# A change to a kernel

A Trainium2 kernel in Tile. Each change is traced through the code before it is run; then its result is given, and at the end why.

## The inputs

From the reference program:

~~~python
D_MODEL = 1024
BATCH = 1
SEQ = 1024
DEPTH = 1
PLE_DIM = 256
D_FF = 2816
SSM_GROUP_CH = 16
SSM_GROUPS = 32
D_SSM = SSM_GROUPS * SSM_GROUP_CH
SSM_STATE = 64
GMLP_HEADS = 8
GMLP_HEAD_DIM = 64
D_GMLP = GMLP_HEADS * GMLP_HEAD_DIM
CHUNK = 128
D_IN = D_SSM + 2 * D_GMLP + 2 * D_MODEL
LN_EPS = 1e-5
DEEPNORM_ALPHA = (2.0 * DEPTH) ** 0.25
DEEPNORM_BETA = (8.0 * DEPTH) ** -0.25
kernel_name = "hybrid_s5_gmlp_macaron_deepnorm"
_first_inputs = setup_inputs
_narrow_inputs = setup_inputs
~~~

The reference program's inputs, by name, type and shape:

~~~text
x: float32 [1, 1024, 1024]
p: float32 [1, 1, 1024, 256]
ffn1_w_in: float32 [1, 1024, 5632]
ffn1_w_out: float32 [1, 2816, 1024]
ln1_g: float32 [1, 1024]
ln1_b: float32 [1, 1024]
mix_w_in: float32 [1, 1024, 3584]
ssm_lambda_re: float32 [1, 32, 64]
ssm_lambda_im: float32 [1, 32, 64]
ssm_log_dt: float32 [1, 32]
ssm_b_re: float32 [1, 32, 64, 16]
ssm_b_im: float32 [1, 32, 64, 16]
ssm_c_re: float32 [1, 32, 16, 64]
ssm_c_im: float32 [1, 32, 16, 64]
ssm_d: float32 [1, 512]
ssm_glu_w: float32 [1, 512, 512]
ssm_glu_b: float32 [1, 512]
gmlp_ln_g: float32 [1, 512]
gmlp_ln_b: float32 [1, 512]
gmlp_w_s: float32 [1, 8, 128, 128]
gmlp_b_s: float32 [1, 8, 128]
up_a: float32 [1, 512, 1024]
up_b: float32 [1, 512, 1024]
mix_w_out: float32 [1, 1024, 1024]
ln2_g: float32 [1, 1024]
ln2_b: float32 [1, 1024]
ffn2_w_in: float32 [1, 1024, 5632]
ffn2_w_out: float32 [1, 2816, 1024]
ln3_g: float32 [1, 1024]
ln3_b: float32 [1, 1024]
ple_w_proj: float32 [1, 256, 1024]
ple_w_gate: float32 [1, 1024, 1024]
~~~

## The kernel

This version passes the check below. Parts that the changes do not touch are left out, as marked.

~~~python
import math
from contextlib import ExitStack
import concourse.bass as bass
import concourse.tile as tile
from concourse import mybir
from concourse.masks import make_identity
from concourse._compat import with_exitstack
F32 = mybir.dt.float32
F32R = mybir.dt.float32r
I32 = mybir.dt.int32
AF = mybir.ActivationFunctionType
ALU = mybir.AluOpType
PSUM = bass.MemoryType.PSUM
DRAM = bass.MemoryType.DRAM
P = 128
T = 1024
D = 1024
NT = T // P
KD = D // P
FF = 2816
NF = FF // P
HT = T // 2
# ... lines 23 to 34 left out
WBUFS = 5
RAWBUFS = 3
AHEAD = 3
XC = ("B11", "B21", "B22", "T1", "T2", "T3", "T4")
SWEEPS = ((0, 1, 2), (3, 4, 5), (6, 7))
PSWEEPS = ((0, 4, 1), (5, 2, 6), (3, 7))
LN_US = 13.0
MAGIC = 12582912.0
@with_exitstack
def hybrid_layer(ctx, tc, t, out):
    nc = tc.nc
    DVE, ACT, POOL, PE = nc.vector, nc.scalar, nc.gpsimd, nc.tensor
    def pool(name, bufs=1, side="left", **kw):
        return tc.tile_pool(name=name, bufs=bufs, side=side, **kw)
    const = ctx.enter_context(pool("const"))
    wraw_p = ctx.enter_context(pool("wraw", RAWBUFS))
    wsp_p = ctx.enter_context(pool("wsp", WBUFS))
    ps = ctx.enter_context(tc.tile_pool(name="ps", bufs=6, space=PSUM))
    pst = ctx.enter_context(tc.tile_pool(name="pst", bufs=2, space=PSUM))
    dram = ctx.enter_context(tc.tile_pool(name="dram", bufs=1, space=DRAM))
    def bank(name):
        return ps.tile([P, 512], F32, name=name, tag="mm")
    def tbank(name):
        return pst.tile([P, 512], F32, name=name, tag="tr")
    def split(hi, lo, src):
        ACT.copy(out=hi, in_=src)
        DVE.tensor_sub(out=lo, in0=src, in1=hi.bitcast(F32))
    pe_us = [0.0]
    put_off = []
    def defer(us, key, fn):
        put_off.append((pe_us[0] + us, key, fn))
# ... lines 66 to 77 left out
    def need(*keys):
        run_due(lambda e: e[1] in keys)
    jobs, job_at = [], {}
    made = {}
    def add_job(key, kind, raws):
        job_at[key] = len(jobs)
# ... lines 84 to 93 left out
    def ffn_jobs(nm, w_in, w_out, sweeps):
        for f in range(NF):
            add_job((nm, "h", f), "pair", [[(0, 1024, cols(w_in, f * P, P))], [(0, 1024, cols(w_in, FF + f * P, P))]])
        out_jobs(nm, w_out, NF, sweeps)
    def out_jobs(nm, w_out, n, sweeps):
        for si in range(len(sweeps)):
            for f in range(n):
                add_job((nm, "o", si, f), "out", [[(0, 1024, w_out[f * P:(f + 1) * P, :])]])
    ffn_jobs("f1", w1i, w1o, SWEEPS)
    for nm, c0 in (("zv", 2 * DS), ("za", 0), ("zu", DS)):
        for q in range(4):
            add_unit((nm, q), [(0, 1024, wm[q * 256:(q + 1) * 256, c0:c0 + 512].rearrange("(k p) c -> p k c", p=P))])
    for m in range(KD):
        for nm, c0 in (("ga", 3 * DS), ("gb", 3 * DS + D)):
# ... lines 108 to 113 left out
    ffn_jobs("f2", w2i, w2o, SWEEPS)
# ... lines 115 to 119 left out
    loads = [(ji, pieces) for ji, (_, _, raws) in enumerate(jobs) for pieces in raws]
    first_load = {}
    for li, (ji, _) in enumerate(loads):
        first_load.setdefault(ji, li)
    loaded, g_loaded = [], {}
    phase = {}
    def load_raws(upto):
        while len(loaded) <= min(upto, len(loads) - 1):
            i = len(loaded)
            ji, pieces = loads[i]
            raw = wraw_p.tile([P, 1024], F32, name=f"wr{i}", tag="raw")
            for o, n, src in pieces:
                dst = raw[:, o:o + n]
                if len(src.shape) == 3:
                    dst = dst.rearrange("p (k c) -> p k c", c=src.shape[2])
                nc.sync.dma_start(out=dst, in_=src)
            loaded.append(raw)
    def load_g(ji):
        key, kind, _ = jobs[ji]
        if kind == "out" and ji not in g_loaded and key[0] in phase:
            nm, _, si, f = key
            tts = phase[nm]["sweeps"][si]
            g = phase[nm]["graw"].tile([P, 3 * P], F32, name=f"gr_{nm}_{si}_{f}", tag="graw")
            i = 0
            while i < len(tts):
                n = 1
                while i + n < len(tts) and tts[i + n] == tts[i] + n:
                    n += 1
                nc.sync.dma_start(out=g[:, i * P:(i + n) * P], in_=phase[nm]["g_d"][f, :, tts[i] * P:(tts[i] + n) * P])
                i += n
            g_loaded[ji] = g
    n_made = [0]
    def make_jobs(upto):
        while n_made[0] <= min(upto, len(jobs) - 1):
            i = n_made[0]
            key, kind, raws = jobs[i]
            if kind == "pair" and "pair" not in phase or kind == "out" and key[0] not in phase:
                return
            li = first_load[i]
            load_raws(li + len(raws) - 1)
            if kind == "pair":
                made[key] = make_pair(i, loaded[li], loaded[li + 1])
            else:
                hi = wsp_p.tile([P, 1024], F32R, name=f"wh{i}", tag="hi")
                lo = wsp_p.tile([P, 1024], F32R, name=f"wl{i}", tag="lo")
                split(hi, lo, loaded[li])
                made[key] = (hi, lo)
                if kind == "out":
                    load_g(i)
                    g, ph = g_loaded.pop(i), phase[key[0]]
                    gh = ph["ghl"].tile([P, 3 * P], F32R, name=f"gh{i}", tag="gh")
                    gl = ph["ghl"].tile([P, 3 * P], F32R, name=f"gl{i}", tag="gl")
                    n = len(ph["sweeps"][key[2]]) * P
                    split(gh[:, :n], gl[:, :n], g[:, :n])
                    made[key] += (gh, gl)
            n_made[0] += 1
            upto_l = li + len(raws) - 1 + RAWBUFS
            while len(loaded) <= min(upto_l, len(loads) - 1):
                load_raws(len(loaded))
                load_g(loads[len(loaded) - 1][0])
    def make_pair(i, rg, ru):
        sp_, sm = phase["pair"]
        s12 = sp_.tile([P, 1024], F32, name=f"s12_{i}", tag="s")
        s34 = sp_.tile([P, 1024], F32, name=f"s34_{i}", tag="s")
        a11, a12, a21, a22 = rg[:, :512], rg[:, 512:], ru[:, :512], ru[:, 512:]
        s1, s2, s3, s4 = s12[:, :512], s12[:, 512:], s34[:, :512], s34[:, 512:]
        big = lambda nm: (wsp_p.tile([P, 1024], F32R, name=f"wh{nm}{i}", tag="hi"),
                          wsp_p.tile([P, 1024], F32R, name=f"wl{nm}{i}", tag="lo"))
        b1 = big("a")
        split(*b1, rg)
        DVE.tensor_tensor(out=s1, in0=a21, in1=a22, op=ALU.add)
        DVE.tensor_tensor(out=s2, in0=s1, in1=a11, op=ALU.subtract)
        b2 = big("s")
        split(*b2, s12)
        DVE.tensor_tensor(out=s3, in0=a11, in1=a21, op=ALU.subtract)
        DVE.tensor_tensor(out=s4, in0=a12, in1=s2, op=ALU.subtract)
        b3 = big("t")
        split(*b3, s34)
        b4 = (sm.tile([P, 512], F32R, name=f"wh4_{i}", tag="h4"), sm.tile([P, 512], F32R, name=f"wl4_{i}", tag="l4"))
        split(*b4, a22)
        v = lambda a, o: a[:, o:o + 512].rearrange("p (k c) -> p k c", c=P)
        two = lambda b, o: (v(b[0], o), v(b[1], o))
        return {"A11": two(b1, 0), "A12": two(b1, 512), "S1": two(b2, 0), "S2": two(b2, 512),
                "S3": two(b3, 0), "S4": two(b3, 512), "A22": two(b4, 0)}
    def take(key, ahead):
        make_jobs(job_at[key] + ahead)
        return made.pop(key)
    def unit(key, inner):
        hi, lo = take(key, AHEAD)
        v = lambda a: a.rearrange("p (k c) -> p k c", c=inner)
        return v(hi), v(lo)
    ident = const.tile([P, P], F32, name="ident")
    make_identity(nc, ident)
    def load_ln(p, g, b, n, nm):
# ... lines 214 to 216 left out
        for i, (w, v) in enumerate(((gt, g), (bt, b))):
            nc.gpsimd.dma_start(out=w, in_=v[0].partition_broadcast(P))
            if n == D:
# ... lines 220 to 222 left out
    small = ctx.enter_context(pool("small", 3))
    def normalize(y, n, nm):
        nst = n // 512
        st = small.tile([P, 2, 6], F32, name=f"st_{nm}", tag="st")
        for i in range(nst):
            DVE.bn_stats(out=st[:, i, :], in_=y[:, i * 512:(i + 1) * 512])
        mv = small.tile([P, 2], F32, name=f"mv_{nm}", tag="mv")
        DVE.bn_aggr(out=mv, in_=st[:, :nst, :].rearrange("p a b -> p (a b)"))
        r = small.tile([P, 4], F32, name=f"rs_{nm}", tag="rs")
        h, rv, w = r[:, 0:1], r[:, 1:2], r[:, 2:3]
        DVE.tensor_scalar(out=h, in0=mv[:, 1:2], scalar1=EPS, scalar2=0.5, op0=ALU.add, op1=ALU.mult)
        DVE.tensor_scalar(out=rv.bitcast(I32), in0=h.bitcast(I32), scalar1=-0.5,
                          scalar2=float(0x5F3759DF - (1 << 22) - (1 << 31)), op0=ALU.mult, op1=ALU.add)
        for _ in range(3):
            DVE.scalar_tensor_tensor(out=w, in0=rv, scalar=h, in1=rv, op0=ALU.mult, op1=ALU.mult)
            DVE.scalar_tensor_tensor(out=rv, in0=w, scalar=-1.5, in1=rv, op0=ALU.add, op1=ALU.mult)
        DVE.tensor_scalar(out=y, in0=y, scalar1=mv[:, 0:1], scalar2=rv, op0=ALU.subtract, op1=ALU.mult)
    def to_T(src, xh, xl, tt, nm, tmp=None, gbT=None, qs=(0, 1)):
        for q in qs:
            tb = tbank(f"xt_{nm}_{tt}_{q}")
            for i in range(4):
                k = 4 * q + i
                PE.transpose(tb[:, i * P:(i + 1) * P], src[:, k * P:(k + 1) * P], ident)
            if gbT is not None:
                xf = tmp.tile([P, 512], F32, name=f"xf_{nm}_{tt}_{q}", tag="sg")
                for i in range(4):
                    k = 4 * q + i
                    ACT.activation(out=xf[:, i * P:(i + 1) * P], in_=tb[:, i * P:(i + 1) * P], func=AF.Identity,
                                   scale=gbT[:, 0, k:k + 1], bias=gbT[:, 1, k:k + 1])
                tb = xf
            split(xh[:, 4 * q:4 * q + 4, tt * P:(tt + 1) * P], xl[:, 4 * q:4 * q + 4, tt * P:(tt + 1) * P],
                  tb.rearrange("p (k c) -> p k c", c=P))
    halves = {}
    def to_blocks(src, xc, tt, nm, tmp, gbT=None, qs=(0, 1)):
        j, h = tt % 4, tt // 4
        for q in qs:
            tb = tbank(f"xt_{nm}_{tt}_{q}")
            for i in range(4):
                k = 4 * q + i
                PE.transpose(tb[:, i * P:(i + 1) * P], src[:, k * P:(k + 1) * P], ident)
            if q == 0:
                halves[nm, tt] = tmp.tile([P, 1024], F32, name=f"xr_{nm}_{tt}", tag="s")
            xr = halves[nm, tt][:, q * 512:(q + 1) * 512]
            if gbT is None:
                ACT.copy(out=xr, in_=tb)
            else:
                for i in range(4):
                    k = 4 * q + i
                    ACT.activation(out=xr[:, i * P:(i + 1) * P], in_=tb[:, i * P:(i + 1) * P], func=AF.Identity,
                                   scale=gbT[:, 0, k:k + 1], bias=gbT[:, 1, k:k + 1])
            def put(name, x):
                cs = slice(j * P, (j + 1) * P)
                split(xc[name][0][:, :, cs], xc[name][1][:, :, cs], x.rearrange("p (k c) -> p k c", c=P))
            if (h, q) != (1, 0):
                put(("B11", "B21", None, "B22")[2 * h + q], xr)
        if 1 not in qs or h == 0:
            return
        x11, x12, x21, x22 = (halves[nm, j + 4 * h_][:, q_ * 512:(q_ + 1) * 512] for q_ in range(2) for h_ in range(2))
        sub = lambda o, a, b: DVE.tensor_tensor(out=o, in0=a, in1=b, op=ALU.subtract)
        sub(x11, x12, x11)
        put("T1", x11)
        sub(x12, x22, x12)
        sub(x22, x22, x11)
        put("T2", x22)
# ... lines 287 to 299 stand in the diff
            PE.matmul(idle[:, 0:P], lhsT=ident, rhs=ident, start=True, stop=True)
    def mm3(acc, a, b, start, stop):
        (ah, al), (bh, bl) = a, b
        PE.matmul(acc, lhsT=ah, rhs=bh, start=start, stop=False)
        PE.matmul(acc, lhsT=ah, rhs=bl, start=False, stop=False)
        PE.matmul(acc, lhsT=al, rhs=bh, start=False, stop=stop)
        pe_us[0] += 3 * 0.216 * bh.shape[-1] / 512
    def three(acc, terms):
        n = len(terms)
        for i, (a, b) in enumerate(terms):
# ... lines 310 to 313 left out
    def snake(accs, n, lhs, rhs, done):
# ... lines 315 to 318 left out
        for q in order:
            for i, acc in enumerate(accs):
# ... lines 321 to 326 left out
    def prod(acc, cs, a, b, start, stop):
        for k in range(HK):
            tick()
            (ah, al), (bh, bl) = (x[:, k, :] for x in a), (x[:, k, cs] for x in b)
            for i, (p, q) in enumerate(((ah, bh), (ah, bl), (al, bh))):
                PE.matmul(acc[:, cs], lhsT=p, rhs=q, start=start and k == 0 and i == 0, stop=stop and k == HK - 1 and i == 2,
                          skip_group_check=True)
            pe_us[0] += 3 * 0.233 * bh.shape[-1] / 512
# ... lines 335 to 343 stand in the diff
            need(*[("x", 4 * h + j) for j in range(cs.start // P, cs.stop // P) for h in range(2)])
            p = lambda acc, a, b, start, stop: prod(acc, cs, w[a], xc[b], start, stop)
            p(b1, "A11", "B11", True, False)
            ACT.copy(out=s1, in_=b1[:, cs])
            p(b3, "S1", "T1", True, False)
            ACT.copy(out=s5, in_=b3[:, cs])
            p(b1, "S2", "T2", False, False)
            ACT.copy(out=s2, in_=b1[:, cs])
            p(b2, "A12", "B21", True, True)
            DVE.tensor_tensor(out=s1, in0=s1, in1=b2[:, cs], op=ALU.add)
            ACT.activation(out=s1, in_=s1, func=AF.Silu)
            p(b1, "S3", "T3", False, False)
            ACT.copy(out=s3, in_=b1[:, cs])
            p(b3, "S4", "B22", False, True)
            DVE.tensor_tensor(out=s2, in0=s2, in1=b3[:, cs], op=ALU.add)
            ACT.activation(out=s2, in_=s2, func=AF.Silu)
            DVE.tensor_tensor(out=s3, in0=s3, in1=s5, op=ALU.add)
            p(b1, "A22", "T4", False, True)
            DVE.scalar_tensor_tensor(out=s1, in0=s1, scalar=0.5, in1=b1[:, cs], op0=ALU.mult, op1=ALU.mult)
            DVE.scalar_tensor_tensor(out=s2, in0=s2, scalar=0.5, in1=s3, op0=ALU.mult, op1=ALU.mult)
# ... lines 364 to 373 stand in the diff
            ops = {}
            tail = 2
            def products(f, i, tt):
                wh, wl, gh, gl = ops[f]
                c = slice(i * P, (i + 1) * P)
                for dh in range(2):
                    ds_ = slice(dh * 512, (dh + 1) * 512)
                    mm3(po[tt, dh], (gh[:, c], gl[:, c]), (wh[:, ds_], wl[:, ds_]), f == 0, f == n - 1)
            ys = {}
            for f in range(n - tail):
                ops[f] = take((nm, "o", si, f), AHEAD)
                for i, tt in enumerate(tts):
                    tick()
                    products(f, i, tt)
# ... lines 388 to 397 stand in the diff
                    products(f, i, tt)
                y = ys[tt]
                for dh in range(2):
                    ds_ = slice(dh * 512, (dh + 1) * 512)
# ... lines 402 to 411 stand in the diff
    x_v = t["x"][0].rearrange("(n p) d -> n p d", p=P)
    g1_d = dram.tile([NF, P, T], F32, name="g1_d")
    g2_d = dram.tile([NF, P, T], F32, name="g2_d")
    mix_d = dram.tile([KD, P, T], F32, name="mix_d")
    x1_d = dram.tile([NT, P, D], F32, name="x1_d")
# ... lines 417 to 444 stand in the diff
    xt_p = xt_stack.enter_context(pool("xt1", side="right"))
    xh = xt_p.tile([P, KD, T], F32R, name="xh")
    xl = xt_p.tile([P, KD, T], F32R, name="xl")
    def store(x_d):
        return lambda tt: lambda y: nc.gpsimd.dma_start(out=x_d[tt], in_=y)
# ... lines 450 to 456 stand in the diff
    prm = ssm_params(nc, par_p, pool, t, ident, tbank, par, lambda: tc.manual_schedule(engines={POOL.engine}))
    def after1(tt, y):
        def keep():
# ... lines 460 to 466 stand in the diff
            nc.gpsimd.dma_start(out=y, in_=src(tt))
# ... lines 468 to 474 stand in the diff
    z1 = slots_stack.enter_context(pool("z1"))
    def z_block(nm, lhs, evac):
        us = [unit((nm, q), 512) for q in range(4)]
        for half in range(2):
            need(*[("x", 4 * half + i) for i in range(4)])
            accs = [bank(f"p{nm}_{4 * half + i}") for i in range(4)]
            snake(accs, KD, lambda i, k: (lhs(xh, k, 4 * half + i), lhs(xl, k, 4 * half + i)),
                  lambda k: at(us[k // 2], slice(None), k % 2), lambda i, acc: evac(4 * half + i, acc))
    with ExitStack() as mx:
# ... lines 484 to 486 left out
        last = {}
        def ev_v(tt, pz):
            ACT.activation(out=v[:, tt, :], in_=pz, func=AF.Gelu_apprx_tanh)
            normalize(v[:, tt, :], 512, f"v_{tt}")
            last["v"] = DVE.tensor_tensor(out=v[:, tt, :], in0=v[:, tt, :], in1=gbv[0], op=ALU.mult)
            last["p"] = POOL.tensor_tensor(out=v[:, tt, :], in0=v[:, tt, :], in1=gbv[1], op=ALU.add)
# ... lines 493 to 496 left out
        z2 = slots_stack.enter_context(pool("z2"))
        mp = mx.enter_context(pool("mp"))
        sigp = mx.enter_context(pool("sigp", 2))
# ... lines 500 to 504 left out
        POOL.affine_select(out=wsn, in_=wsn, pattern=[[0, HEADS], [-1, CHUNK]], compare_op=ALU.is_ge, fill=0.0,
                           base=0, channel_multiplier=1)
        def ws_T(q):
            tb = tbank(f"ws_{q}")
            for i in range(4):
                PE.transpose(tb[:, i * P:(i + 1) * P], wsn[:, 4 * q + i, :], ident)
            ACT.copy(out=wst[:, 4 * q:4 * q + 4, :], in_=tb.rearrange("p (h s) -> p h s", s=CHUNK))
        for q in range(2):
            defer(50.0, ("ws", q), lambda q=q: ws_T(q))
        za = z2.tile([P, NG, QS, CH], F32, name="za", tag="za")
        def ev_a(s, pz):
            last["a"] = ACT.copy(out=za[:, :, QS - 1 - s, :], in_=pz.rearrange("p (g i) -> p g i", i=CH))
        z_block("za", strided, ev_a)
        xg = z2.tile([P, NG, NCK], F32, name="xg", tag="zb")
        def xg_T(q):
            tb = tbank(f"xg_{q}")
            for i in range(4):
                PE.transpose(tb[:, i * P:(i + 1) * P], za[:, 4 * q + i, :, :].rearrange("p s i -> p (s i)"), ident)
            (ACT.copy if q % 2 else DVE.tensor_copy)(out=xg[:, 4 * q:4 * q + 4, :], in_=tb.rearrange("p (g c) -> p g c", c=NCK))
        for q in range(NG // 4):
            defer(3.0 + 1.3 * q, ("xg", q), lambda q=q: xg_T(q))
        u = z2.tile([P, NT, 512], F32, name="u", tag="za")
        z_block("zu", nat, lambda tt, pz: ACT.activation(out=u[:, tt, :], in_=pz, func=AF.Gelu_apprx_tanh))
        need(("ws", 0), ("ws", 1))
# ... lines 529 to 535 left out
        def gate(m, gi, h):
# ... lines 537 to 540 left out
            hs = slice(h * 512, (h + 1) * 512)
# ... lines 542 to 552 left out
        def y_T(j, q):
            tb = tbank(f"yt_{j}_{q}")
            for i in range(4):
                PE.transpose(tb[:, i * P:(i + 1) * P], y[:, 4 * q + i, j * P:(j + 1) * P], ident)
            v_ = lambda a: a[:, j, :].rearrange("p (c s) -> p s c", s=QS)[:, 4 * q:4 * q + 4, :]
            split(v_(yg["h"]), v_(yg["l"]), tb.rearrange("p (s c) -> p s c", c=NCK))
        for i in range(4 * KD):
            if i % 3 == 0 and i // 3 <= n_slices:
                with ExitStack() as st:
                    for ins in last.values() if i == 0 else ():
                        st.enter_context(tc.issue_after(ins.ins))
                    more = next(slices, None) is not None
                if not more:
                    ssm_stack.close()
                    glp = mx.enter_context(pool("glp"))
# ... lines 568 to 571 left out
                    for j in range(8):
                        defer(9.0 + 1.6 * j, ("y", j), lambda j=j: y_T(j // 2, j % 2))
            gate(i // 4, (i // 2) % 2, i % 2)
        need(*[("y", j) for j in range(8)])
        xt_stack.close()
        ab_stack = ExitStack()
        yb_p = ab_stack.enter_context(pool("yb", side="right"))
        ybh = yb_p.tile([P, 4, T], F32R, name="ybh")
        ybl = yb_p.tile([P, 4, T], F32R, name="ybl")
        def yb_T(h, j):
            tb = tbank(f"yb_{h}_{j}")
            for i in range(4):
                PE.transpose(tb[:, i * P:(i + 1) * P], u[:, 4 * h + i, j * P:(j + 1) * P], ident)
            hs = slice(h * 512, (h + 1) * 512)
            split(ybh[:, j, hs], ybl[:, j, hs], tb)
        wgl = [unit(("gl", q), DS) for q in range(2)]
        for j in range(8):
            defer(1.0 + 2.4 * j, ("yb", j), lambda j=j: yb_T(j // 4, j % 4))
        ya = z1.tile([P, 4, T], F32, name="ya", tag="z")
        for h in range(2):
            hs = slice(h * 512, (h + 1) * 512)
            for j in range(4):
                pg = bank(f"pglu_{h}_{j}")
                js = slice(j * P, (j + 1) * P)
                three(pg, [((wgl[k // 2][0][:, k % 2, js], wgl[k // 2][1][:, k % 2, js]),
                            (yg["h"][:, k, hs], yg["l"][:, k, hs])) for k in range(4)])
                sg = glp.tile([P, 512], F32, name=f"glu_{h}_{j}", tag=f"glu{j % 2}")
                ACT.activation(out=sg, in_=pg, func=AF.Sigmoid, bias=par["glu_b"][:, j:j + 1])
                POOL.tensor_tensor(out=ya[:, j, hs], in0=yg["h"][:, j, hs].bitcast(F32), in1=yg["l"][:, j, hs].bitcast(F32), op=ALU.add)
                DVE.tensor_tensor(out=ya[:, j, hs], in0=ya[:, j, hs], in1=sg, op=ALU.mult)
    ya_p = ab_stack.enter_context(pool("ya", side="right"))
    yah = ya_p.tile([P, 4, T], F32R, name="yah")
    yal = ya_p.tile([P, 4, T], F32R, name="yal")
    for h in range(2):
        hs = slice(h * 512, (h + 1) * 512)
        for j in range(4):
            split(yah[:, j, hs], yal[:, j, hs], ya[:, j, hs])
# ... lines 609 to 615 stand in the diff
        for m in range(KD):
            w = unit(("up", m), P)
            hh = [slice(h * 512, (h + 1) * 512) for h in range(2)]
            sg = [[tmp.tile([P, 512], F32, name=f"s{nm}_{m}_{h}", tag=tg) for nm, tg in (("ga", "sg"), ("gb", "gf"))]
                  for h in range(2)]
            acc = [[bank(f"p{nm}_{m}_{h}") for nm in ("ua", "ub")] for h in range(2)]
# ... lines 622 to 624 left out
            for gi, (yh, yl) in ((1, (ybh, ybl)), (0, (yah, yal))):
                for h, hs in enumerate(hh):
                    three(acc[h][gi], [(at(w, slice(None), 4 * gi + k), (yh[:, k, hs], yl[:, k, hs])) for k in range(4)])
            for h, hs in enumerate(hh):
# ... lines 629 to 631 left out
                nc.gpsimd.dma_start(out=mix_d[m, :, hs], in_=sg[h][0])
    ab_stack.close()
    xc_stack = ExitStack()
    xc = blocks_of(xc_stack.enter_context(pool("xc2", side="right")), "2")
    gbT2 = const.tile([P, 2, KD], F32, name="lnT_2")
    for i, v in enumerate((t["ln2_g"], t["ln2_b"])):
        nc.gpsimd.dma_start(out=gbT2[:, i, :], in_=v[0].rearrange("(k p) -> p k", p=P), allow_slow_non_contiguous=True)
    def after2(tt, y):
        norm_tile(y, tt, "x2", lambda qs: to_blocks(y, xc, tt, "x2", sp_, gbT2, qs),
# ... lines 641 to 651 stand in the diff
    xl = xt_p.tile([P, KD, T], F32R, name="xl3")
    tmp = ctx.enter_context(pool("t3", 2, side="right"))
    gb3 = load_ln(ctx.enter_context(pool("ln3", side="right")), t["ln3_g"], t["ln3_b"], D, "3")
    gb2 = load_ln(out_stack.enter_context(pool("ln2", side="right")), t["ln2_g"], t["ln2_b"], D, "2")
    def x2(tt):
        y = xa[:, tt, :]
        nc.gpsimd.dma_start(out=y, in_=x2_d[tt])
        POOL.tensor_tensor(out=y, in0=y, in1=gb2[0], op=ALU.mult)
        POOL.tensor_tensor(out=y, in0=y, in1=gb2[1], op=ALU.add)
        return y
    def after3(tt, y):
# ... lines 663 to 669 stand in the diff
        pr = pp_.tile([P, NT, 256], F32, name="pr")
        nc.sync.dma_start(out=pr, in_=t["p"][0, 0].rearrange("(n p) d -> p n d", p=P))
        pth = pp_.tile([P, 2, T], F32R, name="pth")
        ptl = pp_.tile([P, 2, T], F32R, name="ptl")
        def p_T(q, k):
            tb = tbank(f"pt_{k}_{q}")
            for i in range(4):
                PE.transpose(tb[:, i * P:(i + 1) * P], pr[:, 4 * q + i, k * P:(k + 1) * P], ident)
            split(pth[:, k, q * 512:(q + 1) * 512], ptl[:, k, q * 512:(q + 1) * 512], tb)
        for q in range(2):
            for k in range(2):
                defer(13.0 + 20.0 * q + 1.5 * k, ("p", q), lambda q=q, k=k: p_T(q, k))
        for dh in range(2):
            ds_ = slice(dh * 512, (dh + 1) * 512)
# ... lines 684 to 687 left out
            def embed(t0):
                need(("p", t0 // 4))
                for tt in (t0, t0 + 1):
                    acc, sg = bank(f"ppp_{dh}_{tt}"), gates.pop(tt)
                    three(acc, [((cut(pth, tt, k), cut(ptl, tt, k)), at(wp, slice(None), k)) for k in range(2)])
                    DVE.tensor_tensor(out=sg, in0=sg, in1=acc, op=ALU.mult)
                    DVE.tensor_tensor(out=sg, in0=sg, in1=xa[:, tt, ds_], op=ALU.add)
                    nc.scalar.dma_start(out=out[0, tt * P:(tt + 1) * P, ds_], in_=sg)
            for t0 in range(0, NT, 2):
                def gated(i, acc):
                    sg = plt_p.tile([P, 512], F32, name=f"ple_{dh}_{t0 + i}", tag="sg")
                    ACT.activation(out=sg, in_=acc, func=AF.Sigmoid)
                    gates[t0 + i] = sg
                need(("x", t0), ("x", t0 + 1))
                snake([bank(f"ppg_{dh}_{t0 + i}") for i in range(2)], KD,
                      lambda i, k: (cut(xh, t0 + i, k), cut(xl, t0 + i, k)), lambda k: at(us[k // 2], slice(None), k % 2), gated)
# ... lines 704 to 706 left out
def ssm_params(nc, const, pool, t, ident, tbank, par, manual):
    DVE, ACT, POOL, PE = nc.vector, nc.scalar, nc.gpsimd, nc.tensor
    NP_ = NG // 2
    def keep(nm, shape):
        par[nm] = const.tile(shape, F32, name=f"par_{nm}")
        return par[nm]
    with pool("sprm") as sp:
# ... lines 714 to 718 left out
        def tt(op, a, b, o=None):
            o = new() if o is None else o
            DVE.tensor_tensor(out=o, in0=a, in1=b, op=op)
            return o
        def tsc(a, s1, op0, s2=None, op1=None, o=None):
            o = new() if o is None else o
            if op1 is None:
                DVE.tensor_scalar(out=o, in0=a, scalar1=s1, scalar2=None, op0=op0)
            else:
                DVE.tensor_scalar(out=o, in0=a, scalar1=s1, scalar2=s2, op0=op0, op1=op1)
            return o
        def stt(a, s, b, op0, op1, o=None):
            o = new() if o is None else o
# ... lines 732 to 735 left out
        sub = lambda a, b, o=None: tt(ALU.subtract, a, b, o)
        with manual():
# ... lines 738 to 747 left out
            for i, nm in enumerate(("ssm_b_re", "ssm_b_im")):
                nc.gpsimd.dma_start(out=bl[:, i], in_=t[nm][0].rearrange("(t a) p i -> (a p) t i", a=2))
            cl = sp.tile([P, 2, 4, 2, NS], F32, name="sprm_c")
            for i, nm in enumerate(("ssm_c_re", "ssm_c_im")):
                for dup in range(2):
                    nc.gpsimd.dma_start(out=cl[:, i, :, dup, :], in_=t[nm][0].rearrange("(q g) i p -> (g i) q p", q=4))
            dm = keep("dm", [CH, NG, CH])
            nc.gpsimd.dma_start(out=dm.rearrange("p g i -> p (g i)"), in_=t["ssm_d"][0].partition_broadcast(CH))
            POOL.affine_select(out=dm, in_=dm, pattern=[[0, NG], [1, CH]], compare_op=ALU.is_equal, fill=0.0, base=0,
                               channel_multiplier=-1)
            nc.gpsimd.dma_start(out=par["glu_b"], in_=t["ssm_glu_b"][0].rearrange("(j p) -> p j", p=P), allow_slow_non_contiguous=True)
        yield
        def rint(a, o=None):
            return tsc(a, MAGIC, ALU.add, -MAGIC, ALU.add, o)
        def exp(x):
# ... lines 763 to 774 left out
            for m in (n1, n2):
                e = new()
                tsc(m, 127.0, ALU.add, 8388608.0, ALU.mult, e.bitcast(I32))
                mul(q, e, q)
            DVE.tensor_copy(out=res, in_=q)
# ... lines 780 to 786 stand in the diff
        stt(k, -4.837512969970703125e-4, r, ALU.mult, ALU.add, r)
        stt(k, -7.54978995489188216e-8, r, ALU.mult, ALU.add, r)
        r2 = mul(r, r)
        s = tsc(r2, 1.0 / 362880, ALU.mult)
# ... lines 791 to 800 stand in the diff
        cq = tsc(ja, -1.0, ALU.mult, 1.0, ALU.add)
        sq = stt(ja, -2.0, j, ALU.add, ALU.mult)
        tsc(sq, -1.0, ALU.mult, o=sq)
        ur, ui = new(), new()
        a1, a2 = mul(c_, cq), mul(s, sq)
        sub(a1, a2, ur)
# ... lines 807 to 812 stand in the diff
        DVE.memset(pi[:, :, 0:1], 0.0)
        ar, ai = pr[:, :, 1], pi[:, :, 1]
        mul(mag, ur, ar)
        mul(mag, ui, ai)
        big = sp.tile([P, 2, NP_, CH], F32, name="sprm_big")
        n = 1
        while n < QS:
            shp = [P, NP_, n]
            x1, x2 = big[:, 0, :, 0:n], big[:, 1, :, 0:n]
            tr = pr[:, :, n:n + 1].to_broadcast(shp)
            ti = pi[:, :, n:n + 1].to_broadcast(shp)
            fr, fi = pr[:, :, 1:n + 1], pi[:, :, 1:n + 1]
            mul(fr, tr, x1)
            mul(fi, ti, x2)
            sub(x1, x2, pr[:, :, n + 1:2 * n + 1])
            mul(fr, ti, x1)
# ... lines 829 to 834 stand in the diff
        mul(m8, m8, m8)
        rot = keep("rot", [P, 2, 7, NP_])
        b1, b2 = new(), new()
        cr, ci = ur, ui
        for lev in range(-3, 7):
            orr, oi = (rot[:, 0, lev, :], rot[:, 1, lev, :]) if lev >= 0 else (new(), new())
            if lev == -3:
                DVE.tensor_copy(out=orr, in_=cr)
                DVE.tensor_copy(out=oi, in_=ci)
            else:
                mul(cr, cr, b1)
                mul(ci, ci, b2)
                sub(b1, b2, orr)
                stt(cr, 2.0, ci, ALU.mult, ALU.mult, oi)
            mul(orr, orr, b1)
            mul(oi, oi, b2)
            add(b1, b2, b1)
            tsc(b1, -0.5, ALU.mult, 1.5, ALU.add, b1)
# ... lines 853 to 858 stand in the diff
        add(den, d2, den)
        DVE.reciprocal(out=den, in_=den)
        q1, q2 = mul(nr, lre), mul(ai, lim)
        add(q1, q2, q1)
        cfr = mul(q1, den, q1)
        q3 = mul(ai, lre, q2)
# ... lines 865 to 870 stand in the diff
        cfi_b = cfi.unsqueeze(2).to_broadcast(shp)
        mul(cfr_b, bl[:, 0], bb[:, 0])
        mul(cfi_b, bl[:, 1], bb[:, 1])
        sub(bb[:, 0], bb[:, 1], bb[:, 0])
# ... lines 875 to 880 stand in the diff
            for q in range(4):
                PE.transpose(tb[:, q * P:(q + 1) * P], cl[:, i, q].rearrange("p a b -> p (a b)"), ident)
            tv = tb.rearrange("p (t a i) -> p t a i", a=2, i=CH)
            for a in range(2):
                hp = slice(a * NS, (a + 1) * NS)
                DVE.tensor_copy(out=ct[hp, i], in_=tv[hp, :, a, :])
    yield
def ssm_slices(nc, sp, bank, tbank, par, ident, xg, y, defer, need):
    DVE, ACT, POOL, PE = nc.vector, nc.scalar, nc.gpsimd, nc.tensor
    SL = 2
# ... lines 891 to 896 left out
    for z in (cbd, dmat):
        POOL.memset(z, 0.0)
    for sl in range(NG // SG):
        t0 = sl * SL
        tsl = slice(t0, t0 + SL)
        def tmp(nm, n=SL * P):
            return sp.tile([P, n], F32, name=f"ssm_{nm}_{sl}", tag=nm)
        def cmul(eng, or_, oi, ar, ai, br, bi, x1, x2, conj=False):
            eng.tensor_tensor(out=x1, in0=ar, in1=br, op=ALU.mult)
            eng.tensor_tensor(out=x2, in0=ai, in1=bi, op=ALU.mult)
            eng.tensor_tensor(out=or_, in0=x1, in1=x2, op=ALU.add if conj else ALU.subtract)
            eng.tensor_tensor(out=x1, in0=ai, in1=br, op=ALU.mult)
            eng.tensor_tensor(out=x2, in0=ar, in1=bi, op=ALU.mult)
            eng.tensor_tensor(out=oi, in0=x1, in1=x2, op=ALU.subtract if conj else ALU.add)
        shp = [P, SL, QS, CH]
        v4 = lambda a: a.rearrange("p (t s i) -> p t s i", t=SL, i=CH)
        px1, px2 = tmp("px1"), tmp("px2")
# ... lines 914 to 917 left out
        cmul(POOL, v4(qm[:, 0, :]), v4(qm[:, 1, :]), bc_s(pr), bc_s(pi), bc_i(bb[:, 0, tsl, :]), bc_i(bb[:, 1, tsl, :]),
             v4(px1), v4(px2))
        tb = tbank(f"ssm_wt_{sl}")
        for ri in range(2):
            for tl in range(SL):
                j = ri * SL + tl
                PE.transpose(tb[:, j * P:(j + 1) * P], qm[:, ri, tl * P:(tl + 1) * P], ident)
        tv = tb.rearrange("p (r g n) -> p r g n", r=2, n=NS)
# ... lines 926 to 928 left out
        for a in range(2):
            hp = slice(a * NS, (a + 1) * NS)
# ... lines 931 to 933 left out
        px3 = tmp("px3")
        POOL.tensor_tensor(out=v4(px1), in0=bc_s(pr), in1=ctr, op=ALU.mult)
        POOL.tensor_tensor(out=v4(px2), in0=bc_s(pi), in1=cti, op=ALU.mult)
        POOL.tensor_tensor(out=px3, in0=px1, in1=px2, op=ALU.subtract)
        POOL.tensor_tensor(out=v4(px1), in0=bc_s(pi), in1=ctr, op=ALU.mult)
        POOL.tensor_tensor(out=v4(px2), in0=bc_s(pr), in1=cti, op=ALU.mult)
        POOL.tensor_tensor(out=px1, in0=px1, in1=px2, op=ALU.add)
# ... lines 941 to 952 left out
        DVE.tensor_tensor(out=kt[0:CH, :], in0=kt[0:CH, :],
                          in1=dm[:, sl * SG:(sl + 1) * SG, :].rearrange("p g i -> p (g i)"), op=ALU.add)
# ... lines 955 to 957 left out
        x1, x2 = tmp("x1"), tmp("x2")
# ... lines 959 to 963 left out
        for lev in range(7):
            s3 = [P, SL, n]
# ... lines 966 to 970 left out
        def states(sl=sl, t0=t0, tmp=tmp, e=e, er=er, ei=ei, x1=x1, x2=x2):
# ... lines 972 to 983 left out
            for ri in range(2):
                for tl in range(SL):
                    cs = slice(tl * P, (tl + 1) * P)
# ... lines 987 to 1035 left out
~~~

## The check

Each version is built for the chip and then run in the instruction-level simulator with its race detector on. The run must end, and the outputs must be finite and agree with the reference within bounds. A version can fail by a data race, a semaphore race, a deadlock, NaN or inf, wrong values, a read of memory that it has not written, or a refusal by the build. The simulator fills memory that was never written with NaN and refuses most reads of bytes that still belong to an earlier tile. Tile gives a tile its slot at its first write; tiles of one tag take their slots in the order in which the code first writes them, while other ready work may be reordered; a deadlock over slots is found when the kernel is built.

## Change 1, to the kernel above

~~~diff
--- before.py
+++ after.py
@@ -287,13 +287,18 @@
         put("T3", x12)
         sub(x21, x21, x22)
         put("T4", x21)
-    def norm_tile(y, tt, nm, transposed, keep):
-        normalize(y, D, f"{nm}_{tt}")
+    def norm_tile(y, tt, nm, transposed, keep, wait=0.0):
+        def first():
+            normalize(y, D, f"{nm}_{tt}")
+            defer(LN_US + wait / 2, ("x", tt), lambda: transposed((0,)))
         def rest():
             transposed((1,))
             keep()
-        defer(LN_US, ("x", tt), lambda: transposed((0,)))
-        defer(LN_US + 1.9, ("x", tt), rest)
+        if wait:
+            defer(wait, ("x", tt), first)
+        else:
+            first()
+        defer(wait * 1.5 + LN_US + 1.9 + (4.0 if wait else 0.0), ("x", tt), rest)
     def keep_busy(n):
         idle = bank("idle")
         for _ in range(n):
@@ -335,9 +340,9 @@
     def hidden(nm, xc, g_d, ep, cut):
         for f, cs in [(0, slice(0, cut)), (0, slice(cut, HT))] + [(f, slice(0, HT)) for f in range(1, NF)]:
             if cs.start == 0:
-                w, (b1, b2, b3), es = (take((nm, "h", f), 0), [bank(f"p{b}_{nm}_{f}") for b in range(3)],
-                                       [ep.tile([P, HT], F32, name=f"e{b}_{nm}_{f}", tag=f"e{b}", bufs=2 if b < 2 else 1)
-                                        for b in range(4)])
+                w, es = take((nm, "h", f), 0), [ep.tile([P, HT], F32, name=f"e{b}_{nm}_{f}", tag=f"e{b}",
+                                                        bufs=2 if b < 2 else 1) for b in range(4)]
+            b1, b2, b3 = (bank(f"p{b}_{nm}_{f}_{cs.start}") for b in range(3))
             if cs.stop == HT:
                 make_jobs(job_at[nm, "h", f] + 1)
             s1, s2, s3, s5 = (e[:, cs] for e in es)
@@ -364,10 +369,10 @@
             if cs.stop == HT:
                 for h in range(2):
                     nc.gpsimd.dma_start(out=g_d[f, :, h * HT:(h + 1) * HT], in_=es[h])
-    def out_pools(es, nm, sweeps, g_d):
+    def out_pools(es, nm, sweeps, g_d, bufs=3):
         phase[nm] = dict(sweeps=sweeps, g_d=g_d, graw=es.enter_context(pool(f"graw_{nm}", 3)),
-                         ghl=es.enter_context(pool(f"ghl_{nm}", 3)))
-    def out_phase(nm, n, y_of, after, hooks={}):
+                         ghl=es.enter_context(pool(f"ghl_{nm}", bufs)))
+    def out_phase(nm, n, y_of, after, hook=None):
         sweeps = phase[nm]["sweeps"]
         for si, tts in enumerate(sweeps):
             po = {(tt, dh): bank(f"po_{nm}_{tt}_{dh}") for tt in tts for dh in range(2)}
@@ -388,10 +393,12 @@
                 if f == (n - tail) // 2:
                     for tt in tts:
                         ys[tt] = y_of(tt)
-                if (si, f) in hooks:
-                    hooks[si, f]()
+                if hook is not None:
+                    hook(si, f)
             for f in range(n - tail, n):
                 ops[f] = take((nm, "o", si, f), AHEAD)
+            if si == len(sweeps) - 1:
+                make_jobs(job_at[nm, "o", si, n - 1] + 1)
             for i, tt in enumerate(tts):
                 for f in range(n - tail, n):
                     tick()
@@ -402,10 +409,10 @@
                     DVE.scalar_tensor_tensor(out=y[:, ds_], in0=y[:, ds_], scalar=ALPHA, in1=po[tt, dh],
                                              op0=ALU.mult, op1=ALU.add)
                 after(tt, y)
-    def stage_in(es, nm, sp_):
-        phase["pair"] = sp_, es.enter_context(pool(f"sm_{nm}", 1))
+    def pair_pools(es, nm):
+        phase["pair"] = es.enter_context(pool(f"sp_{nm}", 3)), es.enter_context(pool(f"sm_{nm}", 1))
         es.callback(phase.pop, "pair")
-        return es.enter_context(pool(f"ev_{nm}", 2))
+        return phase["pair"][0]
     def blocks_of(p, nm):
         return {x: [p.tile([P, HK, HT], F32R, name=f"{x}{hl}_{nm}") for hl in "hl"] for x in XC}
     par = {"glu_b": const.tile([P, 4], F32, name="glu_b")}
@@ -417,28 +424,51 @@
     x2_d = dram.tile([NT, P, D], F32, name="x2_d")
     with pool("xc1", side="right") as xc_p, ExitStack() as hs:
         xc = blocks_of(xc_p, "1")
-        xtmp = hs.enter_context(pool("sp1", 3))
-        ep = stage_in(hs, "f1", xtmp)
-        to_x0 = lambda tt: to_blocks(xs.pop(tt), xc, tt, "x0", xtmp)
+        xtmp = pair_pools(hs, "f1")
+        ep = hs.enter_context(pool("ev1", 2))
+        xs = {}
+        def load_x(tt):
+            xs[tt] = wsp_p.tile([P, D], F32, name=f"xs{tt}", tag="lo" if tt % 2 else "hi")
+            nc.sync.dma_start(out=xs[tt], in_=x_v[tt])
+        def x_blocks(j, eng):
+            xa, xb = xs.pop(j), xs.pop(j + 4)
+            lo, hi = slice(0, 512), slice(512, 1024)
+            t13, t24 = (xtmp.tile([P, 1024], F32, name=f"xd{i}_{j}", tag="s") for i in range(2))
+            for o, p, q in ((t13[:, lo], xb[:, lo], xa[:, lo]),
+                            (t24[:, lo], xb[:, hi], t13[:, lo]),
+                            (t13[:, hi], xb[:, hi], xb[:, lo]),
+                            (t24[:, hi], xa[:, hi], t24[:, lo])):
+                eng.tensor_tensor(out=o, in0=p, in1=q, op=ALU.subtract)
+            return [("B11", xa[:, lo]), ("B21", xa[:, hi]), ("B22", xb[:, hi]), ("T1", t13[:, lo]), ("T2", t24[:, lo]),
+                    ("T3", t13[:, hi]), ("T4", t24[:, hi])]
+        def x_T(j, name, src):
+            tb = tbank(f"xt_x0_{j}_{name}")
+            for i in range(4):
+                PE.transpose(tb[:, i * P:(i + 1) * P], src[:, i * P:(i + 1) * P], ident)
+            cs = slice(j * P, (j + 1) * P)
+            split(xc[name][0][:, :, cs], xc[name][1][:, :, cs], tb.rearrange("p (k c) -> p k c", c=P))
         with tc.manual_schedule(engines={nc.sync.engine, nc.scalar.engine, nc.vector.engine}):
-            xs = {}
-            def load_x(tt):
-                xs[tt] = wsp_p.tile([P, D], F32, name=f"xs{tt}", tag="lo" if tt % 2 else "hi")
-                nc.sync.dma_start(out=xs[tt], in_=x_v[tt])
-            for tt in (0, 4, 1, 5):
+            for tt in (0, 4):
                 load_x(tt)
             load_raws(1)
+            for tt in (1, 5, 2, 6, 3, 7):
+                load_x(tt)
             warm = const.tile([P, 1], F32, name="warm")
             ACT.activation(out=warm, in_=ident[:, 0:1], func=AF.Silu)
-            keep_busy(7)
-            for tt in (0, 4, 1, 5):
-                to_x0(tt)
-                keep_busy(8)
+            keep_busy(14)
+            blocks = {0: x_blocks(0, DVE)}
+            for b in blocks[0]:
+                x_T(0, *b)
+                keep_busy(3)
             make_jobs(0)
-            for tt in (2, 6, 3, 7):
-                load_x(tt)
-        for i, tt in enumerate((2, 6, 3, 7)):
-            defer(1.0 + 2.0 * i, ("x", tt), lambda tt=tt: to_x0(tt))
+            blocks[1] = x_blocks(1, DVE)
+            for b in blocks[1]:
+                x_T(1, *b)
+                keep_busy(3)
+        for j in (2, 3):
+            blocks[j] = x_blocks(j, POOL)
+            for i, b in enumerate(blocks[j]):
+                defer(1.0 + 4.5 * (j - 2) + 0.6 * i, ("x", j), lambda j=j, b=b: x_T(j, *b))
         hidden("f1", xc, g1_d, ep, 256)
     xt_stack = ExitStack()
     par_p = xt_stack.enter_context(pool("par", side="right"))
@@ -450,7 +480,7 @@
     def norms(nm, gb, transposed, keep):
         return lambda tt, y: norm_tile(y, tt, nm, gb, transposed, keep(tt))
     y_stack, out_stack = ExitStack(), ExitStack()
-    out_pools(out_stack, "f1", SWEEPS, g1_d)
+    out_pools(out_stack, "f1", SWEEPS, g1_d, 5)
     yp = y_stack.enter_context(pool("y1", 3, side="right"))
     tmp = y_stack.enter_context(pool("t1", 2, side="right"))
     gb = load_ln(y_stack.enter_context(pool("ln1", side="right")), t["ln1_g"], t["ln1_b"], D, "1")
@@ -460,7 +490,7 @@
             POOL.tensor_tensor(out=y, in0=y, in1=gb[0], op=ALU.mult)
             POOL.tensor_tensor(out=y, in0=y, in1=gb[1], op=ALU.add)
             nc.gpsimd.dma_start(out=x1_d[tt], in_=y)
-        norm_tile(y, tt, "x1", lambda qs: to_T(y, xh, xl, tt, "x1", tmp, gb[2], qs), keep)
+        norm_tile(y, tt, "x1", lambda qs: to_T(y, xh, xl, tt, "x1", tmp, gb[2], qs), keep, 6.0 * (tt % 3 + 1) if tt < 6 else 0)
     def y_load(p, nm, src):
         def load(tt):
             y = p.tile([P, D], F32, name=f"y_{nm}_{tt}", tag="y")
@@ -468,7 +498,7 @@
             return y
         return load
     out_phase("f1", NF, y_load(yp, "1", lambda tt: x_v[tt]), after1,
-              {(0, 3): lambda: next(prm), (0, 16): lambda: next(prm)})
+              lambda si, f: next(prm, None) if f >= 2 else None)
     out_stack.close()
     sig_d = dram.tile([KD, 2, P, 2, 512], F32, name="sig_d")
     slots_stack = ExitStack()
@@ -609,7 +639,7 @@
     slots_stack.close()
     yp = ctx.enter_context(pool("y2", 3))
     f2_stack = ExitStack()
-    sp_ = f2_stack.enter_context(pool("sp2", 3))
+    sp_ = pair_pools(f2_stack, "f2")
     out_pools(out_stack, "mo", PSWEEPS, mix_d)
     with pool("t2", 2) as tmp:
         need(*[("yb", j) for j in range(8)])
@@ -641,11 +671,11 @@
                   lambda: nc.gpsimd.dma_start(out=x2_d[tt], in_=y))
     out_phase("mo", KD, y_load(yp, "2", lambda tt: x1_d[tt]), after2)
     out_stack.close()
-    ep = stage_in(f2_stack, "f2", sp_)
+    ep = f2_stack.enter_context(pool("ev2", 2))
     hidden("f2", xc, g2_d, ep, 384)
     f2_stack.close()
     xc_stack.close()
-    out_pools(out_stack, "f2", SWEEPS, g2_d)
+    out_pools(out_stack, "f2", SWEEPS, g2_d, 5)
     xa = ctx.enter_context(pool("xa3", side="right")).tile([P, NT, D], F32, name="xa3")
     xt_p = ctx.enter_context(pool("xt3", side="right"))
     xh = xt_p.tile([P, KD, T], F32R, name="xh3")
@@ -663,7 +693,7 @@
         def keep():
             POOL.tensor_tensor(out=y, in0=y, in1=gb3[0], op=ALU.mult)
             POOL.tensor_tensor(out=y, in0=y, in1=gb3[1], op=ALU.add)
-        norm_tile(y, tt, "x3", lambda qs: to_T(y, xh, xl, tt, "x3", tmp, gb3[2], qs), keep)
+        norm_tile(y, tt, "x3", lambda qs: to_T(y, xh, xl, tt, "x3", tmp, gb3[2], qs), keep, 6.0 * (tt % 3 + 1) if tt < 6 else 0)
     out_phase("f2", NF, x2, after3)
     out_stack.close()
     with pool("pl") as pp_, pool("plt", 5) as plt_p:
@@ -780,7 +810,9 @@
             used[0] = keep_ + 1
             return res
         dt = exp(ldt)
+        yield
         mag = exp(mul(lre, dt))
+        yield
         th = mul(lim, dt)
         k = rint(tsc(th, 2.0 / math.pi, ALU.mult))
         r = stt(k, -1.5703125, th, ALU.mult, ALU.add)
@@ -791,10 +823,12 @@
         for c in (-1.0 / 5040, 1.0 / 120, -1.0 / 6):
             stt(s, c, r2, ALU.add, ALU.mult, s)
         stt(s, 1.0, r, ALU.add, ALU.mult, s)
+        yield
         c_ = tsc(r2, -1.0 / 3628800, ALU.mult)
         for c in (1.0 / 40320, -1.0 / 720, 1.0 / 24, -0.5):
             stt(c_, c, r2, ALU.add, ALU.mult, c_)
         tsc(c_, 1.0, ALU.add, o=c_)
+        yield
         k4 = rint(tsc(k, 0.25, ALU.mult))
         j = stt(k4, -4.0, k, ALU.mult, ALU.add)
         ja = tt(ALU.max, j, tsc(j, -1.0, ALU.mult))
@@ -807,6 +841,7 @@
         mul(s, cq, a1)
         mul(c_, sq, a2)
         add(a1, a2, ui)
+        yield
         pw = keep("pw", [P, 2, NP_, QS + 1])
         pr, pi = pw[:, 0], pw[:, 1]
         DVE.memset(pr[:, :, 0:1], 1.0)
@@ -829,6 +864,7 @@
             mul(fi, tr, x2)
             add(x1, x2, pi[:, :, n + 1:2 * n + 1])
             n *= 2
+        yield
         m8 = keep("mag8", [P, NP_])
         mul(mag, mag, m8)
         mul(m8, m8, m8)
@@ -853,6 +889,9 @@
             mul(orr, b1, orr)
             mul(oi, b1, oi)
             cr, ci = orr, oi
+            if lev % 3 == 0:
+                yield
+        yield
         nr = tsc(ar, -1.0, ALU.add)
         den = mul(lre, lre)
         d2 = mul(lim, lim)
@@ -865,6 +904,7 @@
         q4 = mul(nr, lim, d2)
         sub(q3, q4, q3)
         cfi = mul(q3, den, q3)
+        yield
         bb = keep("bb", [P, 2, NP_, CH])
         shp = [P, NP_, CH]
         cfr_b = cfr.unsqueeze(2).to_broadcast(shp)
@@ -875,6 +915,7 @@
         mul(cfr_b, bl[:, 1], bb[:, 1])
         mul(cfi_b, bl[:, 0], bl[:, 0])
         add(bb[:, 1], bl[:, 0], bb[:, 1])
+        yield
         ct = keep("ct", [P, 2, NP_, CH])
         for i in range(2):
             tb = tbank(f"ct_{i}")
~~~

### Trace

**Step 1. The hunks in order.**
- `norm_tile`: gains `wait`. Normalisation and the first transpose become nested deferrals under key ("x", tt).
- `hidden`: PSUM banks are named per (f, cs.start), so f=0 takes six banks in two groups of three.
- `out_pools`: `ghl` gets a `bufs` argument. `out_phase`: takes one hook, plus an extra `make_jobs(... + 1)` in the last sweep.
- `stage_in` becomes `pair_pools`: it opens `sp_` (tag "s", 3 bufs) and `sm_` (1 buf) and sets `phase["pair"]`.
- x input: subtractions are done before the transposes, using `xs` in wsp tags hi/lo and `xd` in tag "s".
- f1 and f2 out phases: ghl gets 5 bufs. `after1` and `after3` pass waits of 6, 12 or 18 for tt<6.
- f2: `pair_pools(f2_stack, "f2")` now runs before the mix and "mo" phases. `ev2` opens after them.
- `ssm_params`: more yields, with `next(prm, None)` for every f >= 2.

**Step 2. Nested deferral.** Can `keep`, which rescales y in place, be traced before `transposed((0,))`? For wait=18, `first` is due at 18, transpose 0 at run+13+9, about 40 to 41.3, and `rest` at 27+13+1.9+4 = 45.9. For wait=6 the times are 22 and 27.9. One `products` adds 2*0.648 = 1.296, so ticks are fine enough. The sweep after tiles 3..5 lasts 22*2*1.296 = 57, so nothing with a wait reaches a forced `need`. The order holds.

**Step 3. y slots.** `y_of` runs at f=10. In sweep 1 that is 11*3.888 = 42.8 after `after(2)`, before tile 2's `rest` at 45.9. The first write of y_5 is therefore traced ahead of y_2's last reads. Those reads need only transpose banks, `xf` and POOL, and none of them depends on y_5. Other ready work may pass the blocked DMA, so there is no cycle.

**Step 4. Hidden banks.** Six "mm" slots exist. f=0 uses three for columns 0:cut and three for the rest. Each group is started afresh with `start=True` on its own b1, b2, b3. b1's later products use start False over the same columns. Closed.

**Step 5. x input.** t13 lo = x21T-style difference xb.lo - xa.lo (T1). t24 lo = xb.hi - T1 (T2). t13 hi = xb.hi - xb.lo (T3). t24 hi = xa.hi - T2 (T4). In the old code x11 = x12 - x11, T3 = x22 - x12, T2 = x22 - T1, T4 = x21 - T2. These are the same values. Eight xs tiles use four hi and four lo slots of five. Key ("x", j) for j = 2, 3 is what `need` asks for with h=0. T-operands of columns 0:256 are written directly.

**Step 6. ssm_params.** Yields: manual, dt, mag, s, c_, ui, powers, levels -3, 0, 3, 6, after the loop, cfi, bb, final = 15. Calls in sweep 0: f = 2..19 = 18. The generator finishes and `sprm` closes inside the sweep, with no other pool opened meanwhile.

**Step 7. Space in the "mo" phase, in bytes per partition.** xc2 114688, wraw 12288, wsp 40960, y2 12288, sp 12288, sm 4096, graw 4608, ghl 9216: 210432. const (512+32+32+64) and small (3*128) add 1024, giving 211456 against about 212,800. It fits on the printed tiles. The f2 out phase comes to about 205440.

**Step 8. What does an early `phase["pair"]` permit?** `make_jobs` stops only on `kind == "pair" and "pair" not in phase`. That guard used to end look-ahead at the last "mo" job. The job list must hold "mo" directly before ("f2","h",0): `ffn_jobs("f2", ...)` follows lines 108-113, which are left out, and no other key is taken between the "mo" phase and `hidden("f2")`. With n=8 and `take(..., AHEAD)`, AHEAD=3, in the last sweep (3, 7):
- f=5 reaches h0,
- f=6 reaches h1,
- f=7 reaches h2.

All three are traced before the tail products and before `after2(3)` and `after2(7)`. The new `make_jobs(... + 1)` adds nothing, because +3 has already run.

**Step 9. Slots for these pairs.** Each pair takes three "hi" and three "lo" tiles (a, s, t), and two "s" tiles (s12, s34). Tag "hi" has 5 slots. With h0 made, they hold f6, f7, h0a, h0s, h0t. The tail products can run and free f6 and f7, so h1a and h1s get slots. h1t then needs the slot of h0a.

**Step 10. When is h0a released?** It holds A11 and A12. `hidden` reads them for f=0 over both column ranges, cut at 384. Columns 384:512 belong to j=3, so `p(b1, "A11", "B11", ...)` there needs B11 from tile 3, written by `put` in `to_blocks` from `xr_x2_3`.

**Step 11. Can xr_x2_3 get a slot?** It is `tmp.tile([P, 1024], ..., tag="s")` with tmp = `sp_`, the same 3-slot tag as s12 and s34. Its first write is traced after h2's, since `after2(3)` comes after the take at f=7. The order in tag "s" is h1 s12, h1 s34, h2 s12, h2 s34, xr_3, xr_7. h1 s12 is freed once h1s is written and s4 is computed. h1 s34 is freed only by `split(*b3, s34)`, which needs h1t. h2 s12 is read by `split(*b2, s12)`, whose hi tile queues behind h1t. h2 s34 is likewise behind. So the three slots hold h1 s34, h2 s12 and h2 s34.

**Step 12. The cycle.** xr_3 waits on a slot of "s", which waits on h1t, which waits on the release of h0a, which waits on the f=0 products over j=3, which wait on xr_3. Could reordering break it? First writes within a tag follow code order, so xr_3 cannot pass h2's tiles. h0a cannot be released before its later readers. In the earlier version `stage_in` ran after the phase, so only the pool `sp2` existed, with no pairs in it. Tag "lo" shows the same pattern.

**Step 13. Weighing.** The deferral order, yields, banks, x blocks and space close. The slot cycle is fixed by code order and not by timing, and precedes any run because the build allocates slots. Forecast: the build reports a deadlock over the "s" and "hi"/"lo" slots at the end of the "mo" phase.

Verdict before the run: it deadlocks (chance of passing: 10 in 100).

### Result

The version deadlocked.

~~~text
DeadlockException: Deadlock detected!
Tile wr3_260 (needed by I-261, InstDMACopy from kernel.py::135) is waiting for a slot of tag 'raw' of pool 'wraw' (bufs=3); all of that tag's slots are held by wr0_120, wr1_122, wr2_258.
Tile xt_x0_1_B22_292 (needed by I-293, InstMatmult from kernel.py::447) is waiting for a slot of tag 'tr' of pool 'pst' (bufs=2); all of that tag's slots are held by xt_x0_1_B11_270, xt_x0_1_B21_281.
Tile wls0_245 (needed by I-247, InstTensorTensor from kernel.py::61) is waiting for a slot of tag 'lo' of pool 'wsp' (bufs=5); all of that tag's slots are held by wla0_239, xs1_124, xs3_132, xs5_126, xs7_134.
If the tiles on a line above must be live at the same time, raise bufs= for their tag or give some of them another tag.
  line 1073, in kernel: with _tile.TileContext(nc) as tc, tc.manual_schedule(engines={nc.tensor.engine}):
~~~

## Trying a fix

`wls0` needs a sixth "lo" slot: `wla0` and odd tiles `xs1`, `xs3`, `xs5`, `xs7` hold all five. The hoisted loads claim four; `make_jobs(0)` needs three more. Step 5 omitted them. DVE and ACT keep code order, so `x_T(1, ...)` splits wait behind `wls0`; `xs1` and `xs5` are freed only behind those splits. `xt_x0_1_B11` and `xt_x0_1_B21` thus fill "tr"; `wr3` waits behind the stalled pair. Tile 1's blocks must precede `make_jobs(0)`: `xs3`, `xs7` and three "lo" tiles then make five, while every load stays early.

The same slip of look-ahead beyond slots is the cycle of steps 8 to 12, set off by the early `pair_pools`. Allowing only one untaken pair cures it without moving the pools.

~~~diff
--- before.py
+++ after.py
@@ -154,5 +154,6 @@
             i = n_made[0]
             key, kind, raws = jobs[i]
-            if kind == "pair" and "pair" not in phase or kind == "out" and key[0] not in phase:
+            if (kind == "pair" and ("pair" not in phase or (key[0], "h", key[2] - 1) in made)
+                    or kind == "out" and key[0] not in phase):
                 return
             li = first_load[i]
@@ -461,9 +462,9 @@
                 x_T(0, *b)
                 keep_busy(3)
-            make_jobs(0)
             blocks[1] = x_blocks(1, DVE)
             for b in blocks[1]:
                 x_T(1, *b)
                 keep_busy(3)
+            make_jobs(0)
         for j in (2, 3):
             blocks[j] = x_blocks(j, POOL)
~~~

Pair 0 now fits five "hi" and five "lo" slots exactly, and tag "s" drains through work placed earlier. In "mo" only h0 is made ahead; h1 follows in `hidden`. No space is added. The risk is a further fault in the out phases, with their nested deferrals and y slots, or in the left-out lines, that the first deadlock hid. Chance of passing: 77 in 100.

The patched version passed the check.

The run confirms that the patch cures the deadlock; it was not run on a chip. The patch gives up preparing pair 0 ahead of tile 1's blocks; moving the loads of tiles 3 and 7 behind `make_jobs(0)` was another place by the same count, so "must precede" is too strong. The try is also wrong that `xs1` is freed only behind the splits of `x_T(1, ...)`: the reads that still hold it are the subtractions of `x_blocks(1, DVE)`, which stand behind `wls0` but before those splits. The move of `make_jobs(0)` was not run without the guard that lets one pair wait, so the "mo" cycle that it answers is unproven, and "only h0 is made ahead" rests on a job order in left-out lines.

## Why change 1 failed

The deciding rule is slots against retained code order: in the manual block a first write that lacks a slot holds every later instruction of its engine, so the release that it needs must not wait on any of those instructions. The rule comes from the code and the message. Before the change, tiles 0, 4, 1 and 5 were transposed before `make_jobs(0)`, and 2, 6, 3 and 7 were loaded after it.

On a chip. The build stops while the instructions are being ordered, so no program exists and nothing reaches a chip.

The trace in hindsight. The outcome was forecast by a cause other than the reported one. Step 5 decided it: "Eight xs tiles use four hi and four lo slots of five" is right, but the count left out the three "lo" tiles of `make_pair`. Step 13 is false where it lets the "x blocks" close and puts the deadlock "at the end of the "mo" phase": the message names f1's opening x tiles.

Steps 8 to 12 describe a second cycle over "s" and "hi"/"lo". Their reach of h0, h1, h2 at f=5, 6, 7 recounts, but the job order rests on left-out lines. Step 8's "stops only on" drops the second half of that line, for "out" jobs, and step 9 names the slot of h0a where that of h0s, last read by `S2` before `A12`, would come free first; neither changes the cycle. No run settles that cycle: the first deadlock came earlier, and the patched version carries a guard against it.

To carry over. When preloaded tiles share a tag with later operands inside a manually ordered block, add the live preloads to the tiles that the next call holds at once under that tag. Where the sum exceeds the slots, check that no release that is needed waits behind the first write that lacks a slot.
